# A change to a kernel

A Trainium2 kernel in raw Bass. Each change is traced through the code before it is run; then its result is given, and at the end why.

## The inputs

From the reference program:

~~~python
D_MODEL = 1024
BATCH = 1
SEQ = 512
DEPTH = 2
HEAD_DIM = 64
ROPE_THETA = 500000.0
ROT_DIMS = HEAD_DIM // 4
NORM_EPS = 1e-6
D_FF = 2816
Q_BLOCK = 128
MASK_BIG = 1e30
NSA_HEADS = 8
NSA_KV_GROUPS = 2
NSA_HPG = NSA_HEADS // NSA_KV_GROUPS
CMP_LEN = 32
CMP_STRIDE = 16
CMP_HIDDEN = 2 * HEAD_DIM
SEL_LEN = 64
SEL_TOPN = 16
SEL_LOCAL = 2
WIN_LEN = 512
DIL_HEADS = 8
DIL_PAIRS = ((128, 1), (512, 4), (2048, 16))
MLA_HEADS = 16
MLA_Q_RANK = 256
MLA_KV_RANK = 128
MLA_NOPE = 64
MLA_ROPE = 32
MLA_V = 64
NSA_Q_W = NSA_HEADS * HEAD_DIM
NSA_KV_W = NSA_KV_GROUPS * HEAD_DIM
NSA_GATE_W = 3 * NSA_HEADS
DIL_W = DIL_HEADS * HEAD_DIM
EVEN_IN_SPLITS = (NSA_Q_W,) + (NSA_KV_W,) * 6 + (NSA_GATE_W,) + (DIL_W,) * 3
EVEN_IN_W = sum(EVEN_IN_SPLITS)
EVEN_OUT_W = NSA_Q_W + DIL_W
MLA_IN_W = MLA_Q_RANK + MLA_KV_RANK + MLA_ROPE
N_EVEN = (DEPTH + 1) // 2
N_ODD = DEPTH // 2
CTX_LEN = 256
GRID_W = 64
N_MIXERS = 3
MIXER_POOL = 0
MIXER_ATTN = 1
MIXER_RET = 2
ATTN_HEADS = 8
def setup_inputs(seed=0):
    out = dict(first_inputs(seed))
    for name, value in second_inputs(seed + 1).items():
        if name != "x":
            out[name + "_2"] = value
    return out
def setup_inputs(seed=0):
    import zlib
    import numpy as np
    out = dict(_drawn_inputs(seed))
    spreads = {}
    factors = {'ffn1_norm': 4.299,
     'ffn2_norm': 4.75,
     'mix_norm': 6.912,
     'nsa_cmp_pos_k': 8.0,
     'nsa_cmp_pos_v': 2.686,
     'mla_q_norm': 8.0,
     'mla_kv_norm': 8.0,
     'final_norm': 2.759,
     'ctx_2': 5.181,
     'ada_b_2': 3.743,
     'pool_b_2': 8.0,
     'pool_scale_2': 3.966,
     'attn_q_gain_2': 8.0,
     'attn_k_gain_2': 8.0,
     'ffn_conv_b_2': 32.722}
    for name, (base, spread) in spreads.items():
        noise = np.random.default_rng([zlib.crc32(name.encode()), seed]).standard_normal(out[name].shape)
        drawn = base * np.exp(spread * noise) if base else spread * noise
        out[name] = jnp.asarray(drawn.astype(out[name].dtype))
    for name, factor in factors.items():
        out[name] = (out[name] * factor).astype(out[name].dtype)
    return out
~~~

## The kernel

This version passes the check below. Parts that the changes do not touch are left out, as marked.

~~~python
from contextlib import ExitStack
import concourse.bass as bass
from concourse import mybir
import numpy as np
F32 = mybir.dt.float32
F32R = mybir.dt.float32r
ALU = mybir.AluOpType
ACT = mybir.ActivationFunctionType
AX = mybir.AxisListType
P = 128
D_MODEL = 1024
KT = D_MODEL // P
# ... lines 13 to 28 left out
    at = 0
# ... lines 30 to 103 left out
class Phase:
    def __init__(self, kind, first=0, n=0, half=0, norm=None, stream=None, mod=None, layer=None, wg=None, wu=None, wd=None,
                 xT=None, x_sig=None, T=None, xin=0, units=0, full=False, per_t=0, tab_in=0, work=None, mask=None, dim=0, heads=None,
# ... lines 107 to 109 left out
        self.wu, self.wd, self.xT, self.x_sig, self.T, self.xin, self.units, self.full = wu, wd, xT, x_sig, T, xin, units, full
        self.per_t, self.tab_in, self.work, self.mask, self.dim, self.heads, self.later = per_t, tab_in, work, mask, dim, heads, later
# ... lines 112 to 118 left out
def build(nc, w, tables, out):
    ctx = ExitStack()
    with ctx:
# ... lines 122 to 124 left out
        def sb(name, shape, dt, at=None):
# ... lines 126 to 158 left out
        def arena(name, shape, dt, at, size=ARENA_SIZE, start=None):
# ... lines 160 to 193 left out
        class Work:
            def __init__(self, tag, at, size, start, width):
                self.sm = arena("scores" + tag, [P, 2, width], F32, at, size, start)
# ... lines 197 to 358 left out
        def attention_plan(heads, blocks, **what):
            full = blocks == "full"
            units = len(heads)
            at = Phase("attention", units=units, heads=heads, full=full, per_t=8 if full else 4, **what)
            at.tab_in = tab_s.planned
            at.s0, at.sm0 = s_s.plan(4 * units), sm_s.plan(4 * units)
            at.p0, at.t0, at.ptd0, at.pta0 = p_s.plan(4 * units), t_s.plan(at.per_t * units), ptd_s.plan(at.per_t // 2 * units), pta_s.plan(at.per_t // 2 * units)
            at.pv0, at.o0, at.step0 = pv_s.plan(at.per_t * units), o_s.plan(units), dve_step.plan(sum(3 if h["gate"] is not None else 1 for h in heads))
# ... lines 367 to 446 left out
        def attn_phase():
# ... lines 448 to 469 left out
            ph.att = attention_plan(heads, "full", work=work_att, mask=zeros[:, :], dim=P, later=[[x] for x in splits[4:]])
# ... lines 471 to 670 left out
        def _(pe):
            mm = nc.tensor.matmul
            def three(dst, hi, lo, rhi, rlo, start, stop):
                mm(dst, hi, rhi, start=start, stop=False)
                mm(dst, hi, rlo, start=False, stop=False)
                return mm(dst, lo, rhi, start=False, stop=stop)
            def w_ready(n, it=None, step=0):
                pe.wait_ge(lo_made.sem, v_at(n + 1, it, step))
            def rows_to_columns(g, bank):
                rows = VECTOR_GROUPS[g]
                nc.tensor.transpose(ps[:, bank, 0:rows], vec_rows[0:rows, g, :], ident[0:rows, 0:rows]).then_inc(tr_s.sem, 1)
            def to_features(src, tiles, k, bank):
                for c in range(tiles):
                    last = nc.tensor.transpose(ps[:, bank, c * P:(c + 1) * P], src[:, c, k * P:(k + 1) * P], ident[:, :])
                last.then_inc(tr_s.sem, 1)
            for k in range(KT):
                if k % 4 == 0:
                    pe.wait_ge((load_x, load_y)[k // 4].sem, (load_x, load_y)[k // 4].planned)
                if k >= 4:
                    pe.wait_ge(x_done.sem, k - 3)
                to_features(x_tok, 4, k, 4 + k % 4)
            pe.wait_ge(load_v.sem, load_v.planned)
            rows_to_columns(0, 3)
            def late_turns():
                pe.wait_ge(load_c.sem, load_c.planned)
                for g in range(1, len(VECTOR_GROUPS)):
                    if g == 4:
                        pe.wait_ge(trc_s.sem, 2)
                    rows_to_columns(g, 5 + (g - 1) % 3)
                for k in range(KT):
                    turn = k + 4
                    if turn - 3 < 4:
                        pe.wait_ge(trc_s.sem, turn - 1)
                    else:
                        pe.wait_ge(c_done.sem, turn - 6)
                    to_features(ctx_tok, 2, k, 5 + turn % 3)
            def attention(at):
                wk, full, per_t, D = at.work, at.full, at.per_t, at.dim
                ring = 2 if full else 4
                units_t = [(c, range(3 * h, 3 * h + 3)) for c in range(4) for h in range(2)] if full else \
                    [(c, range(c + 1)) for c in range(4)]
                def scores(u, c):
                    head = at.heads[u]
                    if c == 0 and head["need"] is not None:
                        pe.wait_ge(qk_lo_s.sem, head["need"])
                    if 4 * u + c >= ring:
                        pe.wait_ge(sm_s.sem, at.sm0 + 4 * u + c - ring + 1)
                    parts = [(0, 512, 2 * (c % 2)), (512, 768, 2 * (c % 2) + 1)] if full else [(0, (c + 1) * P, c)]
                    for first, end, bank in parts:
                        dst = ps[:, bank, 0:end - first]
                        q = [t[:, c * P:(c + 1) * P] for t in head["q"]]
                        k = [t[:, first:end] for t in head["k"]]
                        if len(q) == 2:
                            last = three(dst, q[0], q[1], k[0], k[1], True, True)
                        else:
                            last = mm(dst, q[0], k[0], start=True, stop=True)
                    last.then_inc(s_s.sem, 1)
                def turn_(u, j):
                    c, kbs = units_t[j]
                    pe.wait_ge(p_s.sem, at.p0 + 4 * u + c + 1)
                    if per_t * u + j >= 2:
                        taken, first = ((ptd_s, at.ptd0), (pta_s, at.pta0))[j % 2]
                        pe.wait_ge(taken.sem, first + per_t // 2 * u + j // 2)
                    col = 768 * c if full else (0, 128, 384, 768)[c]
                    for i, kb in enumerate(kbs):
                        last = nc.tensor.transpose(ps[:, 4 + j % 2, i * P:(i + 1) * P],
                                                   wk.sm[:, u % 2, col + kb * P:col + (kb + 1) * P], ident[:, :])
                    last.then_inc(t_s.sem, 1)
                def values(u, j):
                    c, kbs = units_t[j]
                    made, first = ((ptd_s, at.ptd0), (pta_s, at.pta0))[j % 2]
                    pe.wait_ge(made.sem, first + per_t // 2 * u + j // 2 + 1)
                    if j == 0 and u >= 2:
                        pe.wait_ge(o_s.sem, at.o0 + u - 1)
                    for i, kb in enumerate(kbs):
                        last = mm(ps[:, 6 + u % 2, c * D:(c + 1) * D], wk.pT[:, j % 2, i * P:(i + 1) * P],
                                  at.heads[u]["v"](kb), start=(kb == 0), stop=(kb == (5 if full else c)))
                    last.then_inc(pv_s.sem, 1)
                for c in range(4):
                    scores(0, c)
                for u in range(at.units):
# ... lines 752 to 759 stand in the diff
                            turn_(u + 1, 0)
                        values(u, j)
            def project_out(ph, src, n0):
                half = ph.half
                for k in range(KT):
                    if k >= 4:
                        pe.wait_ge(a_lo_s.sem, ph.ol0 + k - 3)
                    for c in range(4):
                        last = nc.tensor.transpose(ps[:, half + k % 4, c * P:(c + 1) * P], src[:, c, k * P:(k + 1) * P],
                                                   ident[:, :])
                    last.then_inc(tr_s.sem, 1)
                for k in range(KT):
                    n = n0 + k
                    w_ready(n)
                    pe.wait_ge(a_lo_s.sem, ph.ol0 + k + 1)
                    for m in range(KT):
                        if k == 0 and m == 4:
                            pe.wait_ge(a_lo_s.sem, ph.ol0 + KT)
                        last = three(ps[:, (half + 4 + m) % 8, :], w_hi[:, n % SLOTS, m * P:(m + 1) * P],
                                     w_lo[:, n % SLOTS, m * P:(m + 1) * P], ph.o_hi[:, k, :], ph.o_lo[:, k, :],
                                     k == 0, k == KT - 1)
                        if k == KT - 1 and m < KT - 1:
                            last.then_inc(down_s.sem, 1)
                    last.then_inc(w_used.sem, 1)
            def feature_sum(ph, T):
                pe.wait_ge(sum_s.sem, ph.sum0 + KT)
                mm(ps[:, (ph.half + 4) % 8, 0:T], ones[:, :], sq_sum[:, 0:T], start=True, stop=True).then_inc(ss_s.sem, 1)
            for ph in phases:
                b = ph.first
                if ph.kind == "even":
                    half = ph.half
                    for g in range(6):
                        W = 280 if g == 2 else 512
                        bank0 = (half + 4 * (g % 2)) % 8
                        if g >= 2:
                            pe.wait_ge(ev_s.sem, ph.ev0 + (0, 0, 4, 8, 11, 15)[g])
                        for j in range(4):
                            n = b + 4 * g + j
                            s = n % SLOTS
                            w_ready(n)
                            for kk in range(2):
                                k = 2 * j + kk
                                if g == 0:
                                    pe.wait_ge(a_lo_s.sem, ph.al0 + k + 1)
                                for t in range(3 if g == 2 else 4):
                                    def cols_of(tensor):
                                        part = tensor[:, s, kk * W:(kk + 1) * W]
                                        at = 152 if (g, t) == (2, 2) else t * P
                                        return part[:, at:at + P]
                                    last = three(ps[:, bank0 + t, :], cols_of(w_hi), cols_of(w_lo), a_hi[:, k, :], a_lo[:, k, :],
                                                 k == 0, k == KT - 1)
                            last.then_inc(w_used.sem, 1)
                        if g == 0:
                            feature_sum(ph, SEQ)
                            pe.wait_ge(root_s.sem, ph.root0 + 1)
                    pe.wait_ge(ev_s.sem, ph.ev0 + 23)
                    pe.wait_ge(sg_s.sem, ph.sg0 + 1)
                    for i, f in enumerate((7, 9, 19, 20, 21, 22, 10)):
                        if i >= 2:
                            pe.wait_ge(vt_s.sem, ph.vt0 + i - 1)
                        for c in range(4):
                            last = nc.tensor.transpose(ps[:, 4 + i % 2, c * P:(c + 1) * P], F[:, f, c * P:(c + 1) * P], ident[:, :])
                        last.then_inc(tv_s.sem, 1)
                    pe.wait_ge(tab_s.sem, ph.tab0 + 16 * 8)
                    g_pos, row, _ = VECTORS["pos"]
                    for r, f in enumerate(ROPED):
                        if r >= 2:
                            pe.wait_ge(rs_s.sem, ph.rs0 + r - 1)
                        mm(ps[:, r % 2, :], swap[:, :], F[:, f, :], start=True, stop=True).then_inc(rp_s.sem, 1)
                        if r == 6:
                            pe.wait_ge(w1_s.sem, 16 * 6)
                        for l in range(4 * (r - 6), 4 * (r - 5)) if 6 <= r < 14 else ():
                            for kv in range(2):
                                r0 = HD * kv
                                last = mm(ps[:, 2 + kv, 0:1], w1[r0:r0 + HD, kv, l, :], cols[r0:r0 + HD, g_pos, row + l:row + l + 1],
                                          start=(l == 0), stop=(l == CMP_LEN - 1))
                                if l == CMP_LEN - 1:
                                    last.then_inc(cm_s.sem, 1)
                    pe.wait_ge(rd_s.sem, ph.rd0 + 1)
                    pe.wait_ge(vt_s.sem, ph.vt0 + 7)
# ... lines 840 to 1171 left out
        def _(act):
# ... lines 1173 to 1199 left out
            def attention(at):
                wk, full, per_t = at.work, at.full, at.per_t
                MX, L = stats[:, 0:2, :], stats[:, 4:6, :]
                def exps(u, c):
                    act.wait_ge(sm_s.sem, at.sm0 + 4 * u + c + 1)
                    col, width = (768 * c, 768) if full else ((0, 128, 384, 768)[c], (c + 1) * P)
# ... lines 1206 to 1208 left out
                def take(u, j):
                    act.wait_ge(t_s.sem, at.t0 + per_t * u + j + 1)
                    if per_t * u + j >= 2:
                        act.wait_ge(pv_s.sem, at.pv0 + per_t * u + j - 1)
                    width = 384 if full else (j + 1) * P
# ... lines 1214 to 1216 left out
                for u in range(at.units):
                    more = u + 1 < at.units
                    for j in range(1, per_t, 2):
                        take(u, j)
                        for c in ((j // 2,) if full else (j - 1, j)) if more else ():
# ... lines 1222 to 1462 left out
        def _(dve):
# ... lines 1464 to 1500 left out
            def attention(at, split0=0):
                wk, full, per_t, D = at.work, at.full, at.per_t, at.dim
# ... lines 1503 to 1508 left out
                def maxima(u, c):
                    dve.wait_ge(s_s.sem, at.s0 + 4 * u + c + 1)
                    if full:
# ... lines 1512 to 1520 left out
                def take(u, j):
                    dve.wait_ge(t_s.sem, at.t0 + per_t * u + j + 1)
                    if per_t * u + j >= 2:
                        dve.wait_ge(pv_s.sem, at.pv0 + per_t * u + j - 1)
                    width = 384 if full else (j + 1) * P
                    v.tensor_copy(wk.pT[:, 0, 0:width], ps[:, 4, 0:width]).then_inc(ptd_s.sem, 1)
                def finish(u):
# ... lines 1528 to 1532 left out
                    if head["gate"] is not None:
                        own_in(v.tensor_tensor(rl.unsqueeze(2), rl.unsqueeze(2), head["gate"], ALU.mult))
                        dve.wait_ge(pv_s.sem, at.pv0 + per_t * (u + 1))
# ... lines 1536 to 1538 left out
                    else:
                        dve.wait_ge(pv_s.sem, at.pv0 + per_t * (u + 1))
# ... lines 1541 to 1544 left out
                for u in range(at.units):
                    more = u + 1 < at.units
                    for j in range(0, per_t, 2):
                        take(u, j)
                        for c in ((j // 2,) if full else (j, j + 1)) if more else ():
# ... lines 1550 to 2042 left out
~~~

## The check

Each version is built for the chip and then run in the instruction-level simulator with its race detector on. The run must end, and the outputs must be finite and agree with the reference within bounds. A version can fail by a data race, a semaphore race, a deadlock, NaN or inf, wrong values, a read of memory that it has not written, or a refusal by the build. The simulator fills memory that was never written with NaN and refuses most reads of bytes that still belong to an earlier tile.

## Change 1, to the kernel above

~~~diff
--- before.py
+++ after.py
@@ -752,8 +752,9 @@
                     if u == 0:
                         turn_(0, 0)
                     for j in range(per_t):
-                        if u + 1 < at.units and j % (per_t // 4) == 0:
-                            scores(u + 1, j // (per_t // 4))
+                        if u + 1 < at.units and j == 0:
+                            for c in range(4):
+                                scores(u + 1, c)
                         if j + 1 < per_t:
                             turn_(u, j + 1)
                         elif u + 1 < at.units:
~~~

### Trace

1. The single hunk is in the PE `attention(at)`. The old code issued `scores(u + 1, j // (per_t // 4))` spread over the j loop. The new code issues `scores(u + 1, 0..3)` together at j == 0, before `turn_(u, 1)` and `values(u, 0)`. It touches PSUM banks 0-3, semaphores `s_s` and `sm_s`, and the position of the `t_s` and `pv_s` increments behind them. No shape, operand or count of increments changes.

2. Old placement. With full, per_t = 8, so scores came at j = 0, 2, 4, 6 for c = 0, 1, 2, 3. Otherwise per_t = 4, and they came at j = 0, 1, 2, 3. Each scores call still increments `s_s` once, in the same (u, c) order, so `s_s` values keep their meaning.

3. Wait inside scores: `if 4 * u + c >= ring: pe.wait_ge(sm_s.sem, at.sm0 + 4 * u + c - ring + 1)`, with ring 2 when full, else 4. For scores(u+1, c) the threshold above sm0 is 4u + c + 5 - ring.

4. Non-full case, ring 4: thresholds are 4u+1, 4u+2, 4u+3 and 4u+4. These are the four blocks of unit u. Can they wait on something behind them on PE? The preceding `turn_(u, 0)` needs `p_s` for block 0 of unit u only. On DVE the blocks of unit u are handled during iteration u-1, at `for c in (... (j, j + 1))`, after take(u-1, 0) and take(u-1, 2). Those need turn_(u-1, 2), which PE issued at j = 1 of iteration u-1. For u = 0 the four blocks belong to the start. So nothing later on PE is needed, and this form does not block.

5. Non-full banks: the destination is bank c for c = 0..3, and each is released by the sm wait of the same block one unit earlier. The earlier issue keeps that wait, so no overlap appears here.

6. Full case, ring 2, at u = 0. Thresholds for scores(1, c) are sm0+3, sm0+4, sm0+5 and sm0+6. Values 1 to 4 stand for unit 0's blocks, 5 for block (1, 0), 6 for block (1, 1). This numbering agrees with `act.wait_ge(sm_s.sem, at.sm0 + 4 * u + c + 1)` in exps.

7. Which engine moves sm from 4 upwards? The increment itself stands in left-out lines. `maxima(u, c)` on DVE waits `s_s` for at.s0 + 4u + c + 1 and is the reader of the score banks, and ACT's exps waits on sm. So sm comes from the DVE handling of block (u, c). The printed DVE loop is `for j in range(0, per_t, 2): take(u, j)`, followed by `for c in ((j // 2,) if full ...) if more`. Hence block (1, 0) follows take(0, 0), block (1, 1) follows take(0, 2), and so on.

8. Run by hand. PE issues turn_(0, 0), then scores(1, 0) on sm >= 3 and scores(1, 1) on sm >= 4, both met by unit 0. DVE take(0, 0) waits `t_s` >= t0+1, given by turn_(0, 0), with no pv wait as 0 < 2. DVE then handles block (1, 0), whose s_s value 5 is reached, and sm becomes 5. PE scores(1, 2) passes.

9. PE now stands at scores(1, 3), waiting sm >= 6. That needs block (1, 1) on DVE, whose s_s count is there, but DVE is first at take(0, 2): `dve.wait_ge(t_s.sem, at.t0 + per_t * u + j + 1)`, t0+3. The third t_s increment comes from turn_(0, 2), which PE issues at j = 1, behind scores(1, 3). Even turn_(0, 1) is behind it.

10. Could ACT free it? Its first take is take(0, 1), waiting t0+2, which turn_(0, 1) gives, also behind the blocked PE wait. Its exps need sm values, and do not raise `t_s`. No other printed increment of `t_s` exists besides `turn_`. The cycle is PE scores(1, 3) → DVE block (1, 1) → DVE take(0, 2) → PE turn_(0, 2) → PE scores(1, 3).

11. Did the old order escape it? scores(1, 3) came at j = 6, after turn_(0, 6), which had been issued at j = 5. DVE could therefore finish take(0, 2) and block (1, 1) first. The spread was load-bearing for ring 2.

12. Is the full form used with more than one unit? `attn_phase` calls `attention_plan(heads, "full", work=work_att, ...)`, with `units = len(heads)`. The heads list is left out, but ATTN_HEADS = 8 and the u % 2 buffering point to several units.

13. Weighing: the non-full phases run clean. The full phase stops on any schedule, because both engines take their queues in order and the cycle involves no timing. No race precedes it, since all bank releases keep their waits. The forecast is a hang in the full attention at the first unit with a successor.

Verdict before the run: it deadlocks (chance of passing: 3 in 100).

### Result

The version deadlocked.

~~~text
DeadlockException: Deadlock detected!
simulate(): machine quiescent with 39 timeline(s) still parked — deadlock:
  core 0 I-12653: parked on SemWait { wait: SyncWait { sync_type: semaphore, id: 158, ant_name: Some("t_s"), wait_mode: sem_ge_imm, wait_value: Some(164), wait_reg: None }, receive_overhead_ns: 8 }
  core 0 I-1276: parked on SemWait { wait: SyncWait { sync_type: semaphore, id: 105, ant_name: Some("lo_made"), wait_mode: sem_ge_imm, wait_value: Some(469), wait_reg: None }, receive_overhead_ns: 0 }
  core 0 I-17229: parked on SemWait { wait: SyncWait { sync_type: semaphore, id: 158, ant_name: Some("t_s"), wait_mode: sem_ge_imm, wait_value: Some(165), wait_reg: None }, receive_overhead_ns: 11 }
  core 0 I-18410: parked on SemWait { wait: SyncWait { sync_type: semaphore, id: 120, ant_name: Some("sq_s"), wait_mode: sem_ge_imm, wait_value: Some(108), wait_reg: None }, receive_overhead_ns: 35 }
  core 0 I-8572: parked on SemWait { wait: SyncWait { sync_type: semaphore, id: 155, ant_name: Some("sm_s"), wait_mode: sem_ge_imm, wait_value: Some(168), wait_reg: None }, receive_overhead_ns: 29 }
[cut]
~~~

## Trying a fix

Step 9 found this fault. With sm0 = t0 = 162, `sm_s` 168 is PE in `scores(1, 3)`, `t_s` 165 is DVE in `take(0, 2)`, and 164 is ACT in `take(0, 1)`. The repair can let `turn_(u, 2)` precede block 3 when full.

~~~diff
--- before.py
+++ after.py
@@ -753,6 +753,6 @@
                         turn_(0, 0)
                     for j in range(per_t):
-                        if u + 1 < at.units and j == 0:
-                            for c in range(4):
+                        if u + 1 < at.units and (j == 0 or full and j == 2):
+                            for c in ((3,) if j else range(3 if full else 4)):
                                 scores(u + 1, c)
                         if j + 1 < per_t:
~~~

At j == 2, `turn_(u, 2)` and `values(u, 0)` are already issued, so DVE can pass `take(u, 2)` and count block (u + 1, 1). `scores(u + 1, 2)` at j == 0 needs only `take(u, 0)`, whose inputs precede it. Order, counts and bank waits stay; the non-full form keeps its group of four. The remaining risk is a left-out wait in `finish` or `maxima`, or a later fault the hang hid; both look small. Chance of passing: 93 in 100.

The patched version passed the check.

The run confirms that three blocks at j == 0 and the fourth at j == 2 let the full form finish; it was not run on a chip. The patch cures the fault: `turn_(u, 2)` now precedes the wait that depends on it. It gives up part of the batch, in the full form only. By the printed waits the fourth block could also stand at j == 1, after `turn_(u, j + 1)`; that order was not run. The left-out lines of `finish` and `maxima` remain unread.

## Why change 1 failed

The deciding rule comes from the code: a wait must not stand ahead, on one in-order instruction stream, of the instruction that leads to its increment. Before the change, the spread over j kept each `turn_` ahead of the wait that rested on it. A chip would hang too: the Trainium skill gives each engine its own instruction stream and lists unsatisfiable semaphore waits as a cause of hangs.

The trace in hindsight. The trace's forecast was right, and steps 9 and 10 decided it. One detail is false. Step 4 says `turn_(u, 0)` "needs `p_s` for block 0 of unit u only"; for u ≥ 1 it also waits for `ptd_s` at ptd0 + per_t // 2 · u, which is ptd0 + 2u in the non-full form. DVE's takes of unit u−1 meet it, so the conclusion stands. Step 7 inferred the `sm_s` producer, whose increment stands in left-out lines, and step 12 guessed that the full form has several units; the parked values, which name no engine, fit both. The patched version keeps the non-full batch of four at j == 0 and passes, which supports step 4's conclusion in the simulator.

To carry over. When a wait is moved earlier on an engine's stream, compute its threshold for every ring depth and trace its producer's queue back. If that producer first needs an instruction now placed behind the wait, and no other increment can fill the count, the kernel hangs.
